# A change to a kernel

A Trainium2 kernel in raw Bass for eight cores. Each change is traced through the code before it is run; then its result is given, and at the end why.

## The inputs

From the reference program:

~~~python
D_MODEL = 1024
BATCH = 1
SEQ = 1024
DEPTH = 1
N_HEADS = 16
HEAD_DIM = 64
MIX_WIDTH = N_HEADS * HEAD_DIM
N_MIXERS = 2
SB_Q_BLOCK = 128
MOBA_BLOCK = 256
MOBA_TOPK = 3
MOBA_Q_CHUNK = 32
REL_BUCKETS = 32
REL_MAX_DIST = 128
LN_EPS = 1e-5
DEEPNORM_ALPHA = (2.0 * DEPTH) ** 0.25
DEEPNORM_BETA = (8.0 * DEPTH) ** -0.25
NEG_INF = -1e30
kernel_name = "hybrid_stickbreak_moba_deepnorm"
_drawn_inputs = setup_inputs
def setup_inputs(seed: int = 0) -> dict:
    key = jax.random.key(seed)
    kx, kin, kout, kg, kb, kr = jax.random.split(key, 6)
    x = jax.random.normal(kx, (BATCH, SEQ, D_MODEL), jnp.float32)
    w_in = jax.random.normal(kin, (DEPTH, D_MODEL, 4 * MIX_WIDTH), jnp.float32) * D_MODEL ** -0.5
    w_out = (jax.random.normal(kout, (DEPTH, MIX_WIDTH, D_MODEL), jnp.float32)
             * MIX_WIDTH ** -0.5 * DEEPNORM_BETA)
    ln_g = 1.0 + 0.02 * jax.random.normal(kg, (DEPTH, D_MODEL), jnp.float32)
    ln_b = 0.02 * jax.random.normal(kb, (DEPTH, D_MODEL), jnp.float32)
    rel_table = 0.2 * jax.random.normal(kr, (REL_BUCKETS, N_HEADS), jnp.float32)
    return {"x": x, "w_in": w_in, "w_out": w_out, "ln_g": ln_g, "ln_b": ln_b,
            "rel_table": rel_table}
def setup_inputs(seed=0):
    import zlib
    import numpy as np
    out = dict(_drawn_inputs(seed))
    spreads = {}
    factors = {}
    for name, (base, spread) in spreads.items():
        noise = np.random.default_rng([zlib.crc32(name.encode()), seed]).standard_normal(out[name].shape)
        drawn = base * np.exp(spread * noise) if base else spread * noise
        out[name] = __import__('jax').numpy.asarray(drawn.astype(out[name].dtype))
    for name, factor in factors.items():
        out[name] = (out[name] * factor).astype(out[name].dtype)
    return out
~~~

## The kernel

This version passes the check below. Parts that the changes do not touch are left out, as marked.

~~~python
from contextlib import ExitStack
import concourse.bass as bass
from concourse import mybir
F32 = mybir.dt.float32
F32R = mybir.dt.float32r
BF16 = mybir.dt.bfloat16
ALU = mybir.AluOpType
ACT = mybir.ActivationFunctionType
CORES = 8
P = 128
SEQ = 1024
DM = 1024
HEAD = 64
PAIRS = DM // (2 * HEAD)
KT = DM // P
ROWS = SEQ // CORES
LATE = ROWS // 2
HALF = SEQ // 2
QH = HALF // P
# ... lines 20 to 29 stand in the diff
PIECE_STARTS = (0, 2, 4)
PIECES = tuple(slice(a * P, b * P) for a, b in zip(PIECE_STARTS, (*PIECE_STARTS[1:], KT)))
PIECE_AFTER = {1: 1, 3: 2}
FIRST_ORDER = ((0, 0), (1, 0), (0, 1), (1, 1), (0, 2), (1, 2), (0, 3), (1, 3), (0, 4), (0, 5), (1, 4), (0, 6), (1, 5),
               (0, 7), (1, 6), (1, 7))
HALVES = (0, 1)
SAME_WEIGHTS = (0, 2, 1)
PROJ = (0, 1)
# ... lines 38 to 115 stand in the diff
        k_lo = sb("k_lo", [P, HALF], F32R)
        k_both = sb("k_both", [P, 2, HALF], F32R)
        q_diag = sb("q_diag", [P, 2, P], F32R)
# ... lines 119 to 126 stand in the diff
        wt1 = sb("wt1", [P, QH, 4, P], F32R)
        osum = sb("osum", [P, 2, ROWS])
        o_whole = sb("o_whole", [P, ROWS])
        gated = sb("gated", [P, ROWS])
        gated_hi = sb("gated_hi", [P, PAIRS, ROWS], F32R)
        gated_lo = sb("gated_lo", [P, PAIRS, ROWS], F32R)
        ident = sb("ident", [P, P])
        ident_r = sb("ident_r", [P, P], F32R)
        first = sb("first", [P, 1 + SEQ], BF16)
        stats = sb("stats", [P, 2, 6])
        moments = sb("moments", [P, 8])
# ... lines 138 to 152 stand in the diff
        x_lo_done = sem("x_lo_done")
        w_hi_done = [sem(f"w_hi_done_{n}") for n in ("qg", "k", "v")]
        w_split = [sem(f"w_split_{n}") for n in ("qg", "k", "v")]
        piece_split = sem("piece_split")
        cleared = sem("cleared")
        k_done = sem("k_done")
        v_done = sem("v_done")
        qg_done = sem("qg_done")
# ... lines 161 to 163 left out
        qg_split = sem("qg_split")
        k_hi_done = sem("k_hi_done")
        k_split = sem("k_split")
        v_hi_done = sem("v_hi_done")
        v_split = sem("v_split")
# ... lines 169 to 176 left out
        o_done = sem("o_done")
        o_moved = sem("o_moved")
        o_summed = sem("o_summed")
        o_added = sem("o_added")
        gated_parts = sem("gated_parts")
        gated_split = sem("gated_split")
        wo_hi_done = sem("wo_hi_done")
        wo_split = sem("wo_split")
        y_done = sem("y_done")
        res_hi_done = sem("res_hi_done")
        res_split = sem("res_split")
        chained = sem("chained")
        var_ready = sem("var_ready")
        root_done = sem("root_done")
        normed = sem("normed")
        stored = sem("stored")
# ... lines 193 to 222 stand in the diff
            engine.wait_ge(o_summed, 2 * p + 2)
            if p:
                engine.wait_ge(gated_parts, 2 * p)
            ops.tensor_tensor(o_whole[:, :], osum[:, 0, :], osum[:, 1, :], ALU.add).then_inc(o_added, 1)
            engine.wait_ge(o_added, p + 1)
            engine.wait_ge(qg_split, p + 1)
# ... lines 229 to 236 stand in the diff
        block = ctx.enter_context(nc.Block())
# ... lines 238 to 252 stand in the diff
                source = xT[n] if n < KT else xT_own
                sp.dma_start(x_raw[:, n % X_BUFS, :], source).then_inc(x_loaded[n % X_BUFS], 16)
            load_piece(0, 0)
            for h in HALVES:
                cols = slice(h * HALF, (h + 1) * HALF)
                sp.dma_start(x_raw[:, 0, cols], xT[0, :, cols]).then_inc(x0_loaded[h], 16)
            load_piece(1, 0)
# ... lines 260 to 292 stand in the diff
            sp.wait_ge(stored, 16 * len(STORES))
        @block.tensor
        def _(pe):
            def project_k(w_tiles, h, k, product, bank, last_product):
                w = w_tiles[product % 2][:, k * P:(k + 1) * P]
                x = (x_hi, x_hi, x_lo)[product][:, k, h * HALF:(h + 1) * HALF]
                last = k == KT - 1 and product == last_product
                mm = nc.tensor.matmul(ps[:, bank, :], w, x, start=(k == 0 and product == 0), stop=last)
                if last:
                    mm.then_inc(k_done, 1)
            def first_pairs():
                for p, k in FIRST_ORDER:
                    order = [(0, 0), (1, 0), (0, 1), (1, 1), (2, 0), (2, 1)] if k == 0 else (
                        [(product, h) for product in range(3) for h in HALVES])
                    for product, h in order:
                        if product == 0:
                            pe.wait_ge(x_hi_done, 1 + h if k == 0 else k + 2)
# ... lines 310 to 357 stand in the diff
                        x = (own_hi, own_hi, own_lo)[product][:, k, :]
                        w = (w_hi, w_lo, w_hi)[product][:, 2 * k * P:2 * (k + 1) * P]
                        last = k == KT - 1 and product == 2
                        mm = nc.tensor.matmul(ps[:, GB, 0:2 * P], x, w, start=(k == 0 and product == 0), stop=last)
                if piece == 1:
                    mm.then_inc(qg_done, 1)
            def turn_qg(p):
                if p == 0:
                    pe.wait_ge(consts_loaded, 32)
                else:
                    pe.wait_ge(qg_split, p)
# ... lines 369 to 371 left out
                mm.then_inc(qg_turned, 1)
            def scores(p, c):
                n = CHUNKS * p + c
                if c == 0:
                    pe.wait_ge(qg_split, p + 1)
                pe.wait_ge(k_split, n + 1)
# ... lines 378 to 389 left out
                mm.then_inc(z_done, 1)
            def turn(p, i):
                n = CHUNKS * p + i
                pe.wait_ge(w_ready, n + 1)
                if n >= 2:
                    pe.wait_ge(turned_split, n - 1)
                else:
                    pe.wait_ge(k_split, k_parts(1, n))
                for t in range(QH):
                    mm = nc.tensor.transpose(ps[:, turn_bank(p, i), t * P:(t + 1) * P], take[:, i, t * P:(t + 1) * P],
                                             ident[:, :])
                mm.then_inc(turned, 1)
# ... lines 402 to 423 stand in the diff
                for product in range(3):
                    g = (gated_hi, gated_hi, gated_lo)[product][:, e, :]
                    w = (wo_hi, wo_lo, wo_hi)[product][:, h, :]
                    last = e == OUT_ORDER[-1] and product == 2
                    mm = nc.tensor.matmul(ps[:, YB[h], :], g, w, start=(e == OUT_ORDER[0] and product == 0), stop=last)
                if last:
                    mm.then_inc(y_done, 1)
            def residual():
                pe.wait_ge(res_split, 1)
# ... lines 433 to 461 left out
        def _(act):
            def copy(dst, src):
                return nc.scalar.activation(dst, src, ACT.Copy)
            def x_high(n):
                act.wait_ge(x_loaded[n % X_BUFS], 16 * (n // X_BUFS + (1 if n % X_BUFS else 0)))
                dst = x_hi[:, n, :] if n < KT else own_hi[:, :, :].rearrange("p k q -> p (k q)")
# ... lines 468 to 484 stand in the diff
                    act.wait_ge(z_done, CHUNKS * p)
                bank = (TB if p == 1 else PROJ)[h]
                if h == 0:
                    copy(k_hi[:, :], ps[:, bank, :]).then_inc(k_hi_done, 1)
                else:
# ... lines 490 to 501 stand in the diff
                act.wait_ge(qg_done, p + 1)
                if p:
                    act.wait_ge(qg_turned, p)
                copy(qg[:, :], ps[:, GB, 0:2 * P]).then_inc(qg_copied, 1)
            def q_high(p):
                if p:
                    act.wait_ge(z_done, CHUNKS * p)
                    act.wait_ge(qg_split, p)
# ... lines 510 to 517 left out
                nc.scalar.activation(g_sig[:, :], ps[:, GB, 3 * P:4 * P], ACT.Sigmoid).then_inc(q_hi_done, 1)
            def sigmoids(p, c):
# ... lines 520 to 525 left out
                nc.scalar.activation(take[:, c, :], z, ACT.Sigmoid, scale=SCALE).then_inc(sigmoids_done, 1)
            def turned_high(p, i):
                act.wait_ge(turned, CHUNKS * p + i + 1)
                if p and i == 0:
                    act.wait_ge(o_done, 2 * p)
# ... lines 531 to 552 stand in the diff
            for h in HALVES:
                cols = slice(h * HALF, (h + 1) * HALF)
                act.wait_ge(x0_loaded[h], 16)
                copy(x_hi[:, 0, cols], x_raw[:, 0, cols]).then_inc(x_hi_done, 1)
            piece_high(1, 0)
# ... lines 558 to 567 stand in the diff
                elif step == "own":
# ... lines 569 to 580 stand in the diff
                    k_high(p, i)
                elif step == "v_read":
                    v_high(p, i)
                elif step == "turn_qg":
# ... lines 585 to 594 left out
        def _(dve):
            def x_low(n):
                dve.wait_ge(x_hi_done, n + 2)
                hi, lo = (x_hi[:, n, :], x_lo[:, n, :]) if n < KT else (
                    t[:, :, :].rearrange("p k q -> p (k q)") for t in (own_hi, own_lo))
                nc.vector.tensor_tensor(lo, x_raw[:, n % X_BUFS, :], hi.bitcast(F32),
                                        ALU.subtract).then_inc(x_lo_done, 1)
# ... lines 602 to 608 stand in the diff
                if h == 0:
                    dve.wait_ge(k_hi_done, CHUNKS * p + 1)
                    nc.vector.tensor_tensor(k_lo[:, :], ps[:, bank, :], k_hi[:, :].bitcast(F32),
                                            ALU.subtract).then_inc(k_split, 1)
                else:
                    for head in range(2):
                        dve.wait_ge(k_hi_done, CHUNKS * p + head + 2)
                        hi, lo = k_both[mine(head), head, :], k_both[mine(1 - head), head, :]
                        nc.vector.tensor_tensor(lo, ps[mine(head), bank, :], hi.bitcast(F32),
# ... lines 618 to 631 stand in the diff
                dve.wait_ge(sigmoids_done, n + 1)
                if n == 0:
                    dve.wait_ge(consts_loaded, 32)
                if c:
                    dve.wait_ge(carried, 2 * (p + 1))
                kept, at = keep[:, c, 0:HALF], first[:, 1 + HALF:]
                if c == 0:
                    kept, at = keep[:, 0, :], first[:, 0:1 + HALF]
                nc.vector.tensor_tensor_scan(kept, kept, at, 1.0 if c else 0.0, ALU.mult, ALU.max).then_inc(scanned, 1)
                dve.wait_ge(scanned, n + 1)
                if c == 0:
                    for head in range(2):
                        nc.vector.tensor_copy(keep[0:LATE, 1 + head, 0:1],
# ... lines 645 to 651 stand in the diff
            def turned_low(p, i):
                dve.wait_ge(turned_hi_done, CHUNKS * p + i + 1)
                hi, lo = turned_parts(i)
# ... lines 655 to 668 stand in the diff
            for h in HALVES:
                cols = slice(h * HALF, (h + 1) * HALF)
                dve.wait_ge(x_hi_done, h + 1)
                nc.vector.tensor_tensor(x_lo[:, 0, cols], x_raw[:, 0, cols], x_hi[:, 0, cols].bitcast(F32),
# ... lines 673 to 688 stand in the diff
                    x_low(KT)
                elif step == "k_read":
                    k_low(p, i)
                elif step == "turn_qg":
# ... lines 693 to 704 left out
            def chain(op, between=None):
# ... lines 706 to 709 left out
                dve.wait_ge(chained, steps[0])
# ... lines 711 to 717 left out
            dve.wait_ge(ln_loaded, 48)
# ... lines 719 to 729 left out
            chain(nc.vector.tensor_tensor(r, r, c, ALU.mult))
            for cols in STORES:
                nc.vector.scalar_tensor_tensor(y[:, cols], y[:, cols], r, ln_par[:, 1, cols], ALU.mult,
                                               ALU.add).then_inc(normed, 1)
# ... lines 734 to 750 stand in the diff
    import ml_dtypes
    import numpy as np
    from concourse.bass_utils import run_bass_kernel_spmd
    x, w_in, w_out = np.asarray(x), np.asarray(w_in), np.asarray(w_out)
    rows = x[0, ::-1]
    q, k, v, g = (w_in[0].reshape(KT, P, 4, PAIRS, P)[:, :, n].transpose(2, 1, 0, 3) for n in range(4))
    shared = {
# ... lines 758 to 764 stand in the diff
        "identity": np.eye(P, dtype=np.float32),
    }
    shared = {n: np.ascontiguousarray(a) for n, a in shared.items()}
    maps = []
    for core in range(CORES):
        own = rows[core::CORES]
        place = np.arange(LATE) * CORES + core + 1
        late = np.concatenate([place, place])[:, None] == np.arange(HALF + 1)
        both = np.concatenate([place - HALF, place])[:, None] == np.arange(HALF)
        first = np.concatenate([late, both], axis=1).astype(ml_dtypes.bfloat16)
# ... lines 775 to 788 left out
    for core in range(CORES):
        y[core::CORES] = np.asarray(r.results[core]["out_y"])
    return y.reshape(1, SEQ, DM)[:, ::-1]
~~~

## The check

Each version is built for the chip and then run in the instruction-level simulator with its race detector on. The run must end, and the outputs must be finite and agree with the reference within bounds. A version can fail by a data race, a semaphore race, a deadlock, NaN or inf, wrong values, a read of memory that it has not written, or a refusal by the build. The simulator fills memory that was never written with NaN and refuses most reads of bytes that still belong to an earlier tile.

## Change 1, to the kernel above

~~~diff
--- before.py
+++ after.py
@@ -20,10 +20,11 @@
 SCALE = float(HEAD) ** -0.5
 ALPHA = 2.0 ** 0.25
 EPS = 1e-5
-QG_, K_, V_ = range(3)
-GROUP = 2
-GROUPS = PAIRS // GROUP
-V_COLS = GROUP * P
+QG_, K_, V_, WO_ = range(4)
+FIRST = 2
+V_PAIRS = 4
+GROUPS = PAIRS // V_PAIRS
+V_COLS = V_PAIRS * P
 W_COLS = (slice(0, 2 * DM), slice(2 * DM, 3 * DM), slice(3 * DM, 3 * DM + KT * V_COLS))
 W_SIZE = W_COLS[V_].stop
 UNITS = tuple(tuple(slice(a, a + DM) for a in range(whole.start, whole.stop, DM)) for whole in W_COLS)
@@ -38,78 +39,80 @@
 ZB = (2, 3)
 GB = 4
 TB = (5, 6)
-OB = (7, GB)
+OB = 7
 YB = PROJ
 X_BUFS = 4
 WARM_UP = 36
 CHUNKS = 3
-V_READS = KT // 2
+K_AFTER_TILES = {2: (0, 6), 5: (1, 2), 6: (1, 6)}
+TILES_AFTER_K = {(0, 0): 0, (1, 0): 4, (1, 4): 5}
+RAWS = 2
+SILUS = 3
 OUT_ORDER = tuple(range(PAIRS))
 STORES = (slice(0, HALF), slice(HALF, 3 * DM // 4), slice(3 * DM // 4, DM))
 def schedule():
-    steps = [("first", 0, 0), ("k_read", 0, 0), ("k_read", 0, 1), ("own", 0, 0), ("split_w", 0, (QG_, 0)),
-             ("split_w", 0, (QG_, 1)), ("split_w", 2, (K_, 0)), ("v", 0, 0), ("v", 0, 1), ("v_read", 0, 0),
-             ("v", 0, 2), ("qg", 0, 0), ("qg", 0, 1), ("v", 0, 3), ("turn_qg", 0, 0), ("v_read", 0, 1),
-             ("split_w", 1, (QG_, 0)), ("split_w", 1, (QG_, 1)), ("v", 0, 4), ("z", 0, 0), ("z", 0, 1), ("v", 0, 5),
-             ("v_read", 0, 2), ("z", 0, 2), ("k_read", 1, 0), ("k_read", 1, 1), ("qg", 1, 0), ("qg", 1, 1),
-             ("split_w", 2, (QG_, 0)), ("split_w", 2, (QG_, 1)), ("v", 0, 6), ("turn_qg", 1, 0), ("turn_w", 0, 0),
-             ("turn_read", 0, 0), ("v", 0, 7), ("v_read", 0, 3), ("turn_w", 0, 1), ("turn_read", 0, 1),
-             ("turn_w", 0, 2), ("turn_read", 0, 2), ("split_w", 1, (V_, 0)), ("split_w", 1, (V_, 1))]
-    steps += [("k", 2, (0, 0)), *values(0), ("gate", 0, 0), ("z", 1, 0), ("k", 2, (0, 1)), ("z", 1, 1), ("z", 1, 2),
-              ("qg", 2, 0), ("qg", 2, 1), ("split_w", 3, (QG_, 0)), ("split_w", 3, (QG_, 1)), ("k", 2, (1, 0)),
-              ("turn_qg", 2, 0), ("turn_w", 1, 0), ("turn_read", 1, 0), ("k_read", 2, 0), ("k", 2, (1, 1)),
-              ("k_read", 2, 1), ("turn_w", 1, 1), ("turn_read", 1, 1), ("turn_w", 1, 2), ("turn_read", 1, 2),
-              ("split_w", 3, (K_, 0)), ("z", 2, 0), ("v", 1, 0), *values(1), ("gate", 1, 0), ("z", 2, 1), ("z", 2, 2),
-              ("v", 1, 1), ("v_read", 1, 0), ("v", 1, 2), ("v", 1, 3), ("v_read", 1, 1)]
-    for p in range(3, PAIRS - 1):
-        o, g = p - 1, p // GROUP
-        next_qg = [("split_w", p + 1, (QG_, 0)), ("split_w", p + 1, (QG_, 1))]
-        next_k = [("split_w", p + 1, (K_, 0))]
-        if p % GROUP == 0:
-            steps += [("qg", p, 0), ("z", o, 1), ("qg", p, 1), ("z", o, 2)] + next_qg
-            steps += [("k", p, (0, 0)), ("k", p, (0, 1)), ("k_read", p, 0), ("turn_w", o, 0), ("turn_read", o, 0),
-                      ("turn_qg", p, 0), ("k", p, (1, 0)), ("turn_w", o, 1), ("turn_read", o, 1), ("turn_w", o, 2),
-                      ("turn_read", o, 2), ("k", p, (1, 1)), ("k_read", p, 1), *values(o), ("gate", o, 0)] + next_k
-            steps += [("z", p, 0), ("v", g, 0), ("z", p, 1), ("z", p, 2), ("v", g, 1), ("v_read", g, 0),
-                      ("v", g, 2), ("v", g, 3), ("v_read", g, 1)]
-        else:
-            steps += [("qg", p, 0), ("qg", p, 1)] + next_qg
-            steps += [("v", g, 4), ("turn_w", o, 0), ("turn_read", o, 0), ("v", g, 5), ("v_read", g, 2),
-                      ("turn_w", o, 1), ("turn_read", o, 1), ("turn_w", o, 2), ("turn_read", o, 2),
-                      ("turn_qg", p, 0), ("v", g, 6), ("v", g, 7), ("v_read", g, 3)]
-            steps += [("split_w", g + 1, (V_, 0)), ("split_w", g + 1, (V_, 1))]
-            steps += [("k", p, (0, 0)), ("values", o, 0), ("o_read", o, 0), ("k", p, (0, 1)), ("k_read", p, 0),
-                      ("values", o, 1), ("o_read", o, 1), ("gate", o, 0)]
-            steps += [("k", p, (1, 0)), ("k", p, (1, 1)), ("k_read", p, 1)] + next_k + [("z", p, 0)]
-    p, o, g = PAIRS - 1, PAIRS - 2, GROUPS - 1
-    steps += [("qg", p, 0), ("qg", p, 1), ("split_wo", 0, 0), ("split_wo", 1, 0), ("k", p, (0, 0)), ("turn_w", o, 0),
-              ("turn_read", o, 0), ("turn_qg", p, 0), ("k", p, (0, 1)), ("k_read", p, 0), ("turn_w", o, 1),
-              ("turn_read", o, 1), ("turn_w", o, 2), ("turn_read", o, 2), ("k", p, (1, 0)), ("split_wo", 3, 0),
-              ("k", p, (1, 1)), ("k_read", p, 1), ("split_wo", 4, 0), ("v", g, 4), ("z", p, 0), ("v", g, 5),
-              ("v_read", g, 2), ("z", p, 1), ("z", p, 2), ("split_wo", 2, 0), ("v", g, 6), ("split_wo", 5, 0),
-              ("turn_w", p, 0), ("v", g, 7), ("v_read", g, 3), ("turn_w", p, 1), ("split_wo", 6, 0), ("out", 0, 0),
-              ("out", 1, 0), ("values", o, 0), ("values", o, 1), ("turn_read", p, 0), ("turn_read", p, 1),
-              ("o_read", o, 0), ("o_read", o, 1), ("gate", o, 0), ("split_wo", 7, 0), ("out", 0, 1), ("out", 1, 1),
-              ("out", 2, 0), ("out", 2, 1), ("turn_w", p, 2), ("turn_read", p, 2), ("out", 3, 0), ("out", 3, 1),
-              *values(p), ("gate", p, 0), ("out", 4, 0), ("out", 4, 1), ("residual", 0, 0), ("out", 5, 0),
-              ("out", 5, 1), ("out", 6, 0), ("out", 7, 0), ("out", 6, 1), ("out", 7, 1)]
+    def split(n, part):
+        return [("split_w", n, (part, u)) for u in range(len(UNITS[part]))]
+    def turn(p, *chunks):
+        return [(step, p, i) for i in chunks for step in ("turn_w", "turn_read")]
+    def tile(g, kt):
+        return [("v", g, kt), ("v_read", g, kt)]
+    first_v = split(0, V_)
+    steps = [("first", 0, 0), *first_v[:3], ("k_read", 0, 0), ("k_read", 0, 1), first_v[3], ("own", 0, 0),
+             *split(0, QG_), *split(2, K_)]
+    steps += [*tile(0, 0), *tile(0, 1), ("qg", 0, 0), ("qg", 0, 1), *split(1, QG_), ("v", 0, 2), ("turn_qg", 0, 0),
+              ("v_read", 0, 2), *tile(0, 3), ("z", 0, 0), ("z", 0, 1), *tile(0, 4), ("z", 0, 2), ("k_read", 1, 0),
+              ("k_read", 1, 1), ("qg", 1, 0), ("qg", 1, 1), *split(2, QG_), *tile(0, 5), ("turn_qg", 1, 0),
+              *turn(0, 0, 1, 2), *tile(0, 6), ("z", 1, 0), ("z", 1, 1), *tile(0, 7), ("z", 1, 2)]
+    steps += [("k", 2, (0, 0)), ("qg", 2, 0), ("qg", 2, 1), *split(3, QG_), *values(0), ("gate", 0, 0),
+              ("k", 2, (0, 1)), ("k_read", 2, 0), ("turn_qg", 2, 0), *turn(1, 0), ("k", 2, (1, 0)), *turn(1, 1, 2),
+              ("split_w", 1, (V_, 0)), ("k", 2, (1, 1)), ("k_read", 2, 1), *values(1), ("gate", 1, 0), *split(3, K_),
+              ("z", 2, 0)]
+    for p in range(3, V_PAIRS + 1):
+        o = p - 1
+        steps += [("qg", p, 0), ("z", o, 1), ("qg", p, 1), ("z", o, 2), *split(p + 1, QG_), ("k", p, (0, 0)),
+                  ("k", p, (0, 1)), ("k_read", p, 0), *turn(o, 0), ("turn_qg", p, 0), ("k", p, (1, 0)), *turn(o, 1, 2),
+                  ("split_w", 1, (V_, 1 if p == 3 else 3)), ("k", p, (1, 1)), ("k_read", p, 1), *values(o),
+                  ("gate", o, 0), *split(p + 1, K_)] + [("split_w", 1, (V_, 2))] * (p == 3) + [("z", p, 0)]
+    steps += [("v", 1, 0), ("z", 4, 1), ("z", 4, 2), ("v_read", 1, 0), *tile(1, 1), ("qg", 5, 0), ("qg", 5, 1),
+              *split(6, QG_), *tile(1, 2), *tile(1, 3), *turn(4, 0, 1, 2), ("turn_qg", 5, 0), ("k", 5, (0, 0)),
+              ("k", 5, (0, 1)), ("k_read", 5, 0), ("k", 5, (1, 0)), ("k", 5, (1, 1)), ("k_read", 5, 1), *split(6, K_),
+              *tile(1, 4), ("z", 5, 0), *tile(1, 5), ("z", 5, 1), ("z", 5, 2), ("qg", 6, 0), ("qg", 6, 1),
+              *split(7, QG_), *tile(1, 6), ("turn_qg", 6, 0), *tile(1, 7)]
+    steps += [("k", 6, (0, 0)), *values(4), ("gate", 4, 0), ("split_wo", 0, 0), ("k", 6, (0, 1)), ("k_read", 6, 0),
+              *turn(5, 0), ("k", 6, (1, 0)), *turn(5, 1, 2), ("split_wo", 1, 0), ("k", 6, (1, 1)), ("k_read", 6, 1),
+              *values(5), ("gate", 5, 0), *split(7, K_), ("z", 6, 0)]
+    steps += [("qg", 7, 0), ("z", 6, 1), ("qg", 7, 1), ("z", 6, 2), ("split_wo", 2, 0), ("k", 7, (0, 0)),
+              ("k", 7, (0, 1)), ("k_read", 7, 0), *turn(6, 0), ("turn_qg", 7, 0), ("split_wo", 3, 0), ("k", 7, (1, 0)),
+              *turn(6, 1, 2), ("split_wo", 4, 0), ("k", 7, (1, 1)), ("k_read", 7, 1), ("z", 7, 0), *values(6),
+              ("gate", 6, 0), ("z", 7, 1), ("z", 7, 2), ("split_wo", 5, 0)]
+    steps += [("out", 0, 0), ("out", 0, 1), ("out", 1, 0), ("out", 1, 1), ("out", 2, 0), ("out", 2, 1), *turn(7, 0, 1),
+              ("out", 3, 0), ("out", 3, 1), *turn(7, 2), ("split_wo", 6, 0), ("res", 0, 0), ("out", 4, 0), ("out", 4, 1),
+              *values(7), ("gate", 7, 0), ("split_wo", 7, 0), ("residual", 0, 0), ("out", 5, 0), ("out", 5, 1),
+              ("out", 6, 0), ("out", 6, 1), ("out", 7, 0), ("out", 7, 1)]
     return steps
 def values(p):
     return [("values", p, 0), ("values", p, 1), ("o_read", p, 0), ("o_read", p, 1)]
 STEPS = schedule()
+RING = [(K_, 0, 0), (V_, 0, 0)] + [(WO_, n, 0) if step == "split_wo" else (i[0], n, i[1]) for step, n, i in STEPS
+                                   if step == "split_wo" or step == "split_w" and n]
+RING_AT = {item: at for at, item in enumerate(RING)}
 def stick_breaking_rows(nc, xT, xT_own, x_own, w_qg, w_k, w_v, w_out, ln_g, ln_b, identity, first_key, out):
     with ExitStack() as ctx:
+        starts = {}
         def sb(name, shape, dt=F32):
+            starts[name] = -(-nc.sbuf_base // 32) * 32
             return ctx.enter_context(nc.sbuf_tensor(name, shape, dt))
+        def over(name, home, column, shape):
+            return nc.alloc_sbuf_tensor_at(name, shape, F32, offset=starts[home] + 4 * column)
         def sem(name):
             return ctx.enter_context(nc.semaphore(name))
         ps = ctx.enter_context(nc.psum_tensor("ps", [P, 8, HALF], F32))
-        x_raw = sb("x_raw", [P, X_BUFS, SEQ])
         x_hi = sb("x_hi", [P, KT, SEQ], F32R)
         x_lo = sb("x_lo", [P, KT, SEQ], F32R)
         own_hi = sb("own_hi", [P, KT, ROWS], F32R)
         own_lo = sb("own_lo", [P, KT, ROWS], F32R)
-        w_raw = sb("w_raw", [P, W_SIZE])
+        w_raw = sb("w_raw", [P, RAWS, DM])
         w_hi = sb("w_hi", [P, W_SIZE], F32R)
         w_lo = sb("w_lo", [P, W_SIZE], F32R)
         k_hi = sb("k_hi", [P, HALF], F32R)
@@ -119,8 +122,8 @@
         q_own = sb("q_own", [P, 2, 2, P], F32R)
         qg = sb("qg", [P, 2 * P])
         g_sig = sb("g_sig", [P, ROWS])
-        silu = sb("silu", [P, 2, ROWS])
-        vv = sb("vv", [P, KT, 2 * GROUP, 2 * HEAD], F32R)
+        silu = sb("silu", [P, SILUS, ROWS])
+        vv = sb("vv", [P, KT, 2 * V_PAIRS, 2 * HEAD], F32R)
         keep = sb("keep", [P, CHUNKS, 1 + HALF])
         take = sb("take", [P, CHUNKS, HALF])
         wt0 = sb("wt0", [P, QH, 2, P], F32R)
@@ -138,15 +141,22 @@
         vv_cols = vv[:, :, :, :].rearrange("p k h d -> p (k h d)")
         take_cols = take[:, :, :].rearrange("p c k -> p (c k)")
         k1_raw, k1_hi, k1_lo = take_cols[:, 0:DM], vv_cols[:, 0:DM], vv_cols[:, DM:2 * DM]
-        ln_par = x_raw[:, 1:3, :]
-        res = x_raw[:, 3, :]
-        y = x_raw[:, 0, :]
+        x_raw = over("x_raw", "vv", (KT - X_BUFS) * DM, [P, X_BUFS, SEQ])
+        v1_raw, v2_raw = (over(f"v{u}_raw", "vv", (u + 1) * DM, [P, DM]) for u in (1, 2))
+        v3_raw, qg0_raw = (over(name, "wt1", at * DM, [P, DM]) for at, name in enumerate(("v3_raw", "qg0_raw")))
+        qg1_raw = over("qg1_raw", "wt0", 0, [P, DM])
+        early_raw = {(V_, 1): v1_raw[:, :], (V_, 2): v2_raw[:, :], (V_, 3): v3_raw[:, :], (QG_, 0): qg0_raw[:, :],
+                     (QG_, 1): qg1_raw[:, :]}
+        ln_par = over("ln_par", "x_hi", DM, [P, 2, DM])
+        res_raw = over("res_raw", "x_hi", 3 * DM, [P, DM])
+        y = over("y", "x_lo", DM, [P, DM])
+        res = res_raw[:, :]
         res_hi, res_lo = (t[:, :, :].rearrange("p k q -> p (k q)") for t in (own_hi, own_lo))
         x0_loaded = [sem(f"x0_loaded{h}") for h in HALVES]
         x_loaded = [sem(f"x_loaded{b}") for b in range(X_BUFS)]
-        w_loaded = [[sem(f"w_loaded_{n}{u}") for u in range(len(units))] for n, units in zip(("qg", "k", "v"), UNITS)]
-        piece_loaded = [[sem(f"piece_loaded{p}{n}") for n in range(len(PIECES))] for p in range(GROUP)]
-        wo_loaded = [sem(f"wo_loaded{e}") for e in range(PAIRS)]
+        raw_loaded = [sem(f"raw_loaded{slot}") for slot in range(RAWS)]
+        early_loaded = {key: sem(f"early_loaded_{('qg', 'k', 'v')[key[0]]}{key[1]}") for key in early_raw}
+        piece_loaded = [[sem(f"piece_loaded{p}{n}") for n in range(len(PIECES))] for p in range(FIRST)]
         consts_loaded = sem("consts_loaded")
         ln_loaded = sem("ln_loaded")
         x_hi_done = sem("x_hi_done")
@@ -193,30 +203,44 @@
         def k_parts(p, h):
             return CHUNKS * p + (1, CHUNKS)[h]
         def hi_count(part, n, u):
-            return len(UNITS[part]) * n + u + 1 if part != K_ else n + 1 + GROUP * (len(PIECES) - 1)
+            return len(UNITS[part]) * n + u + 1 if part != K_ else n + 1 + FIRST * (len(PIECES) - 1)
         def wait_split(engine, part, n, u):
-            if part == K_ and n < GROUP:
-                engine.wait_ge(piece_split, GROUP * (len(PIECES) - 1) + n + 1)
+            if part == WO_:
+                engine.wait_ge(wo_split, WO_ORDER.index(n) + 1)
+            elif part == K_ and n < FIRST:
+                engine.wait_ge(piece_split, FIRST * (len(PIECES) - 1) + n + 1)
             else:
-                engine.wait_ge(w_split[part], n - GROUP + 1 if part == K_ else len(UNITS[part]) * n + u + 1)
+                engine.wait_ge(w_split[part], n - FIRST + 1 if part == K_ else len(UNITS[part]) * n + u + 1)
         def wo_parts(e):
-            if e < 3 or e == 7:
-                at = min(e, 3) * DM
-                return [halves(t[:, at:at + DM]) for t in (w_hi, w_lo)]
-            return [t[:, 2 * (e - 3):2 * (e - 3) + 2, 0:HALF] for t in (x_hi, x_lo)]
-        def wo_raw(e):
-            n = WO_PLACE.get(e, e)
-            return w_raw[:, n * DM:(n + 1) * DM]
+            if e == 7:
+                return [halves(t[:, 0, :]) for t in (x_hi, x_lo)]
+            cols = (*UNITS[V_], *UNITS[QG_], *UNITS[K_])[e]
+            return [halves(t[:, cols]) for t in (w_hi, w_lo)]
+        def raw_of(part, n, u):
+            if n == 0 and (part, u) in early_raw:
+                return early_raw[part, u]
+            return w_raw[:, RING_AT[part, n, u] % RAWS, :]
         def halves(ap):
             return ap.rearrange("p (h c) -> p h c", h=2)
+        def raw_sem(part, n, u):
+            if n == 0 and (part, u) in early_raw:
+                return early_loaded[part, u]
+            return raw_loaded[RING_AT[part, n, u] % RAWS]
+        def wait_raw(engine, part, n, u):
+            if n == 0 and (part, u) in early_raw:
+                engine.wait_ge(early_loaded[part, u], 16)
+            else:
+                at = RING_AT[part, n, u]
+                engine.wait_ge(raw_loaded[at % RAWS], 16 * (at // RAWS + at % RAWS))
         def turned_parts(i):
             tile, slot = ((wt0, 0), (wt1, 0), (wt1, 2))[i]
             return tile[:, :, slot, :], tile[:, :, slot + 1, :]
         def turn_bank(p, i):
             return TB[(CHUNKS * p + i) % 2]
         def value_tiles(j):
-            tiles = vv[:, 2 * j:2 * j + 2, :, :].rearrange("p k h d -> p (k h) d")
-            return tiles[:, :, 0:HEAD], tiles[:, :, HEAD:2 * HEAD]
+            return vv[:, j, :, 0:HEAD], vv[:, j, :, HEAD:2 * HEAD]
+        def o_cols(head):
+            return slice(2 * ROWS * head, 2 * ROWS * (head + 1))
         def mine(head):
             return slice(head * HEAD, (head + 1) * HEAD)
         def gate(engine, ops, p):
@@ -229,8 +253,8 @@
             if p:
                 engine.wait_ge(gated_split, p)
             o = o_whole[:, :]
-            ops.tensor_tensor(gated[:, :], o, silu[:, p % 2, :], ALU.mult).then_inc(gated_parts, 1)
-            ops.tensor_tensor(gated_hi[:, p, :], o, silu[:, p % 2, :], ALU.mult).then_inc(gated_parts, 1)
+            ops.tensor_tensor(gated[:, :], o, silu[:, p % SILUS, :], ALU.mult).then_inc(gated_parts, 1)
+            ops.tensor_tensor(gated_hi[:, p, :], o, silu[:, p % SILUS, :], ALU.mult).then_inc(gated_parts, 1)
             engine.wait_ge(gated_parts, 2 * p + 2)
             ops.tensor_tensor(gated_lo[:, p, :], gated[:, :], gated_hi[:, p, :].bitcast(F32),
                               ALU.subtract).then_inc(gated_split, 1)
@@ -238,15 +262,11 @@
         @block.sync
         def _(sp):
             def load_piece(p, n):
-                raw = k1_raw if p else w_raw[:, W_COLS[K_]]
+                raw = k1_raw if p else raw_of(K_, 0, 0)
                 sp.dma_start(raw[:, PIECES[n]], w_k[p, :, PIECES[n]]).then_inc(piece_loaded[p][n], 16)
-            def load_w(n, part):
-                before = GROUP - 1 if part == K_ and n == GROUP else n - 1
+            def load_w(n, part, u):
                 source = (w_qg, w_k, w_v)[part]
-                for u, cols in enumerate(UNITS[part]):
-                    if before >= 0:
-                        wait_split(sp, part, before, u)
-                    sp.dma_start(w_raw[:, cols], source[n, :, u * DM:(u + 1) * DM]).then_inc(w_loaded[part][u], 16)
+                sp.dma_start(raw_of(part, n, u), source[n, :, u * DM:(u + 1) * DM]).then_inc(raw_sem(part, n, u), 16)
             def load_x(n):
                 if n >= X_BUFS:
                     sp.wait_ge(x_lo_done, n - X_BUFS + 2)
@@ -260,33 +280,27 @@
             for n in range(1, KT):
                 load_x(n)
                 if n in PIECE_AFTER:
-                    for p in range(GROUP):
+                    for p in range(FIRST):
                         load_piece(p, PIECE_AFTER[n])
-            load_w(0, V_)
+            for u in range(len(UNITS[V_])):
+                load_w(0, V_, u)
             load_x(KT)
-            load_w(0, QG_)
+            for u in range(len(UNITS[QG_])):
+                load_w(0, QG_, u)
             sp.dma_start(ident[:, :], identity).then_inc(consts_loaded, 16)
             sp.dma_start(first[:, :], first_key).then_inc(consts_loaded, 16)
-            load_w(GROUP, K_)
-            load_w(1, QG_)
-            load_w(1, V_)
-            for p in range(GROUP, PAIRS):
-                load_w(p, QG_)
-                if p > GROUP:
-                    load_w(p, K_)
-                if p % GROUP and p < PAIRS - 1:
-                    load_w(p // GROUP + 1, V_)
-            sp.wait_ge(x_lo_done, KT + 2)
+            for at in range(RAWS, len(RING)):
+                part, n, u = RING[at]
+                wait_split(sp, *RING[at - RAWS])
+                if part == WO_:
+                    sp.dma_start(raw_of(part, n, u), w_out[n]).then_inc(raw_sem(part, n, u), 16)
+                else:
+                    load_w(n, part, u)
+            sp.wait_ge(k_done, 2 * PAIRS)
+            sp.wait_ge(v_done, KT * GROUPS)
             sp.dma_start(ln_par[:, 0, :], ln_g.broadcast_to([P, DM])).then_inc(ln_loaded, 16)
             sp.dma_start(ln_par[:, 1, :], ln_b.broadcast_to([P, DM])).then_inc(ln_loaded, 16)
             sp.dma_start(res, x_own).then_inc(ln_loaded, 16)
-            for e in (3, 4, 0, 1, 2, 5, 6, 7):
-                if e < 5:
-                    part, u = ((QG_, 0), (QG_, 1), (K_, 0), (V_, 0), (V_, 1))[e]
-                    wait_split(sp, part, (GROUPS if part == V_ else PAIRS) - 1, u)
-                else:
-                    sp.wait_ge(wo_split, WO_ORDER.index(WO_PLACE[e]) + 1)
-                sp.dma_start(wo_raw(e), w_out[e]).then_inc(wo_loaded[e], 16)
             for n, cols in enumerate(STORES):
                 sp.wait_ge(normed, n + 1)
                 sp.dma_start(out[:, cols], y[:, cols]).then_inc(stored, 16)
@@ -310,48 +324,42 @@
                         if product == 2:
                             pe.wait_ge(x_lo_done, 1 + h if k == 0 else k + 2)
                         if k in PIECE_STARTS and product < 2:
-                            pe.wait_ge(piece_split if product else w_hi_done[K_], GROUP * PIECE_STARTS.index(k) + p + 1)
+                            pe.wait_ge(piece_split if product else w_hi_done[K_], FIRST * PIECE_STARTS.index(k) + p + 1)
                         w = (k1_hi, k1_lo) if p else (w_hi[:, W_COLS[K_]], w_lo[:, W_COLS[K_]])
                         project_k(w, h, k, product, (TB if p else PROJ)[h], 2)
             def keys(p, h, piece):
                 if piece == 0:
                     wait_split(pe, K_, p, 0)
-                    if p == PAIRS - 1:
-                        pe.wait_ge(v_split, V_READS * (GROUPS - 1) + h + 1)
-                    elif p % GROUP or p == GROUP:
-                        pe.wait_ge(v_split, V_READS * ((p - 1) // GROUP) + 2 + h + 1)
+                    if p in K_AFTER_TILES:
+                        g, kt = K_AFTER_TILES[p]
+                        pe.wait_ge(v_split, KT * g + kt + h + 1)
                     else:
                         pe.wait_ge(k_split, k_parts(p - 1, h))
                 for k in range(piece * KT // 2, (piece + 1) * KT // 2):
                     for product in SAME_WEIGHTS:
                         project_k((w_hi[:, W_COLS[K_]], w_lo[:, W_COLS[K_]]), h, k, product, PROJ[h], SAME_WEIGHTS[-1])
             def project_v(g, kt):
-                if kt in (0, 2):
-                    pe.wait_ge(k_split, k_parts(GROUP * g, kt // 2))
-                elif kt in (4, 6):
-                    pe.wait_ge(v_split, V_READS * g + kt // 2 - 1)
-                    if g == GROUPS - 1:
-                        pe.wait_ge(k_split, k_parts(PAIRS - 1, kt // 2 - 2))
-                at = kt % 2 * V_COLS
+                if (g, kt - kt % 2) in TILES_AFTER_K:
+                    pe.wait_ge(k_split, k_parts(TILES_AFTER_K[g, kt - kt % 2], kt % 2))
+                else:
+                    pe.wait_ge(v_split, KT * g + kt - 1)
                 for k in range(KT):
-                    if kt == 0 and k % (KT // 2) == 0:
-                        wait_split(pe, V_, g, k // (KT // 2))
+                    if kt == 0 and k % 2 == 0:
+                        wait_split(pe, V_, g, k // 2)
                     start = W_COLS[V_].start + k * V_COLS
                     for product in range(3):
                         x = (x_hi, x_hi, x_lo)[product][:, k, kt * P:(kt + 1) * P]
                         w = (w_hi, w_lo, w_hi)[product][:, start:start + V_COLS]
-                        mm = nc.tensor.matmul(ps[:, PROJ[kt // 2 % 2], at:at + V_COLS], x, w,
-                                              start=(k == 0 and product == 0), stop=(k == KT - 1 and product == 2))
-                if kt % 2:
-                    mm.then_inc(v_done, 1)
+                        mm = nc.tensor.matmul(ps[:, PROJ[kt % 2], :], x, w, start=(k == 0 and product == 0),
+                                              stop=(k == KT - 1 and product == 2))
+                mm.then_inc(v_done, 1)
             def project_qg(p, piece):
                 if piece == 0:
                     if p == 0:
                         pe.wait_ge(x_lo_done, KT + 2)
                     else:
                         pe.wait_ge(qg_copied, p)
-                    if p >= 2:
-                        pe.wait_ge(o_summed, 2 * p - 2)
+                        pe.wait_ge(qg_split, p)
                 wait_split(pe, QG_, p, piece)
                 for k in range(piece * KT // 2, (piece + 1) * KT // 2):
                     for product in range(3):
@@ -402,22 +410,21 @@
             def values(p, head):
                 pe.wait_ge(turned_split, CHUNKS * p + 2 + head)
                 if head == 0:
-                    pe.wait_ge(v_split, V_READS * (p // GROUP + 1))
+                    pe.wait_ge(v_split, KT * (p // V_PAIRS + 1))
                     if p:
-                        pe.wait_ge(o_summed, 2 * p - 1)
-                else:
-                    pe.wait_ge(qg_split, min(p + 2, PAIRS))
-                whole = ps[:, OB[head], 0:2 * ROWS].rearrange("p (b s q) -> p b s q", b=2, s=2)
+                        pe.wait_ge(o_summed, 2 * p)
+                cols = o_cols(head)
+                whole = ps[:, OB, cols].rearrange("p (b s q) -> p b s q", b=2, s=2)
                 for n, kt in enumerate([*range(QH, KT), *range(QH)]):
                     if kt >= QH:
-                        o, w = ps[:, OB[head], 0:2 * ROWS], wt1[:, kt - QH, 2 * head:2 * head + 2, :]
+                        o, w = ps[:, OB, cols], wt1[:, kt - QH, 2 * head:2 * head + 2, :]
                     else:
                         o, w = whole[:, :, 0, :], wt0[:, kt, :, mine(head)]
-                    mm = nc.tensor.matmul(o, vv[:, kt, p % GROUP * 2 + head, :], w, start=(n == 0), stop=(n == KT - 1))
+                    mm = nc.tensor.matmul(o, vv[:, kt, p % V_PAIRS * 2 + head, :], w, start=(n == 0), stop=(n == KT - 1))
                 mm.then_inc(o_done, 1)
             def output(e, h):
                 if e == OUT_ORDER[0]:
-                    pe.wait_ge(v_split, V_READS * GROUPS - 1 + h)
+                    pe.wait_ge(k_split, k_parts(PAIRS - 1, h))
                 pe.wait_ge(gated_split, e + 1)
                 pe.wait_ge(wo_split, WO_ORDER.index(e) + 1)
                 wo_hi, wo_lo = wo_parts(e)
@@ -468,17 +475,17 @@
                 copy(dst, x_raw[:, n % X_BUFS, :]).then_inc(x_hi_done, 1)
             def piece_high(p, n):
                 act.wait_ge(piece_loaded[p][n], 16)
-                raw, hi = (k1_raw, k1_hi) if p else (t[:, W_COLS[K_]] for t in (w_raw, w_hi))
+                raw, hi = (k1_raw, k1_hi) if p else (raw_of(K_, 0, 0), w_hi[:, W_COLS[K_]])
                 copy(hi[:, PIECES[n]], raw[:, PIECES[n]]).then_inc(w_hi_done[K_], 1)
             def w_high(n, part, u):
-                act.wait_ge(w_loaded[part][u], 16 * (n + 1 - (GROUP if part == K_ else 0)))
+                wait_raw(act, part, n, u)
                 if part == QG_ and n:
                     act.wait_ge(qg_done, n)
                 elif part == K_:
-                    act.wait_ge(k_done, 2 * (n if n > GROUP else 1))
+                    act.wait_ge(k_done, 2 * (n if n > FIRST else 1))
                 elif part == V_ and n:
-                    act.wait_ge(v_done, V_READS * n)
-                copy(w_hi[:, UNITS[part][u]], w_raw[:, UNITS[part][u]]).then_inc(w_hi_done[part], 1)
+                    act.wait_ge(v_done, KT * n)
+                copy(w_hi[:, UNITS[part][u]], raw_of(part, n, u)).then_inc(w_hi_done[part], 1)
             def k_high(p, h):
                 act.wait_ge(k_done, 2 * p + h + 1)
                 if p:
@@ -490,12 +497,12 @@
                     for head in range(2):
                         copy(k_both[mine(head), head, :], ps[mine(head), bank, :]).then_inc(k_hi_done, 1)
             def v_high(g, j):
-                act.wait_ge(v_done, V_READS * g + j + 1)
+                act.wait_ge(v_done, KT * g + j + 1)
                 if j == 0:
                     if g:
-                        act.wait_ge(o_done, 2 * GROUP * g)
+                        act.wait_ge(o_done, 2 * V_PAIRS * g)
                     else:
-                        act.wait_ge(k_done, 2 * GROUP)
+                        act.wait_ge(k_done, 2 * FIRST)
                 src = ps[:, PROJ[j % 2], :].rearrange("p (n d) -> p n d", d=HEAD)
                 copy(value_tiles(j)[0], src).then_inc(v_hi_done, 1)
             def copy_qg(p):
@@ -531,22 +538,21 @@
                 src = ps[:, turn_bank(p, i), :].rearrange("p (t q) -> p t q", t=QH)
                 copy(turned_parts(i)[0], src).then_inc(turned_hi_done, 1)
             def move_o(p, head):
-                act.wait_ge(o_done, 2 * p + head + 1)
+                act.wait_ge(o_done, 2 * p + 2)
                 if p:
                     act.wait_ge(o_added, p)
                 other = mine(1 - head)
-                src = ps[other, OB[head], 0:2 * ROWS].rearrange("p (b q) -> p b q", b=2)
+                src = ps[other, OB, o_cols(head)].rearrange("p (b q) -> p b q", b=2)
                 copy(osum[mine(head), :, :], src).then_inc(o_moved, 1)
             def wo_high(e):
-                act.wait_ge(wo_loaded[e], 16)
-                if e < 2:
+                wait_raw(act, WO_, e, 0)
+                if e < 4:
+                    act.wait_ge(v_done, KT * GROUPS)
+                elif e < 6:
                     act.wait_ge(qg_done, PAIRS)
-                elif e == 7:
-                    act.wait_ge(v_done, V_READS * GROUPS)
                 else:
-                    act.wait_ge(v_done, V_READS * (GROUPS - 1) + 2)
-                    act.wait_ge(k_done, 2 * PAIRS - (0 if e == 2 else 1))
-                copy(wo_parts(e)[0], halves(wo_raw(e))).then_inc(wo_hi_done, 1)
+                    act.wait_ge(k_done, 2 * PAIRS)
+                copy(wo_parts(e)[0], halves(raw_of(WO_, e, 0))).then_inc(wo_hi_done, 1)
             act.wait_ge(cleared, 1)
             nc.scalar.activation(g_sig[:, 0:1], keep[:, 0, 0:1], ACT.Sigmoid)
             piece_high(0, 0)
@@ -558,10 +564,8 @@
             for n in range(1, KT):
                 x_high(n)
                 if n in PIECE_AFTER:
-                    for p in range(GROUP):
+                    for p in range(FIRST):
                         piece_high(p, PIECE_AFTER[n])
-            for u in range(2):
-                w_high(0, V_, u)
             for step, p, i in STEPS:
                 if step == "split_w":
                     w_high(p, *i)
@@ -569,12 +573,12 @@
                     x_high(KT)
                 elif step == "split_wo":
                     wo_high(p)
-                    if p == WO_ORDER[1]:
-                        act.wait_ge(ln_loaded, 48)
-                        act.wait_ge(consts_loaded, 32)
-                        act.wait_ge(qg_done, PAIRS)
-                        copy(ident_r[:, :], ident[:, :])
-                        nc.scalar.activation(res_hi, res, ACT.Copy, scale=ALPHA).then_inc(res_hi_done, 1)
+                elif step == "res":
+                    act.wait_ge(ln_loaded, 48)
+                    act.wait_ge(consts_loaded, 32)
+                    act.wait_ge(qg_done, PAIRS)
+                    copy(ident_r[:, :], ident[:, :])
+                    nc.scalar.activation(res_hi, res, ACT.Copy, scale=ALPHA).then_inc(res_hi_done, 1)
                 elif step == "qg" and i == 1:
                     copy_qg(p)
                 elif step == "k_read":
@@ -602,7 +606,7 @@
             def w_low(n, part, u):
                 dve.wait_ge(w_hi_done[part], hi_count(part, n, u))
                 cols = UNITS[part][u]
-                nc.vector.tensor_tensor(w_lo[:, cols], w_raw[:, cols], w_hi[:, cols].bitcast(F32),
+                nc.vector.tensor_tensor(w_lo[:, cols], raw_of(part, n, u), w_hi[:, cols].bitcast(F32),
                                         ALU.subtract).then_inc(w_split[part], 1)
             def k_low(p, h):
                 bank = (TB if p == 1 else PROJ)[h]
@@ -618,14 +622,14 @@
                                                 ALU.subtract).then_inc(k_split, 1)
             def q_low(p):
                 dve.wait_ge(q_hi_done, p + 1)
-                if p >= 2:
-                    dve.wait_ge(gated_parts, 2 * (p - 1))
+                if p >= SILUS:
+                    dve.wait_ge(gated_parts, 2 * (p - SILUS + 1))
                 for head in range(2):
                     src, hi = ps[mine(head), GB, 2 * P:3 * P], q_own[mine(head), head, 0, :].bitcast(F32)
                     nc.vector.tensor_tensor(q_diag[mine(head), 1, mine(head)], src[:, 0:LATE], hi[:, 0:LATE],
                                             ALU.subtract)
                     nc.vector.tensor_tensor(q_own[mine(head), head, 1, :], src, hi, ALU.subtract)
-                nc.vector.tensor_tensor(silu[:, p % 2, :], ps[:, GB, 3 * P:4 * P], g_sig[:, :],
+                nc.vector.tensor_tensor(silu[:, p % SILUS, :], ps[:, GB, 3 * P:4 * P], g_sig[:, :],
                                         ALU.mult).then_inc(qg_split, 1)
             def weights(p, c):
                 n = CHUNKS * p + c
@@ -645,7 +649,7 @@
                                               keep[mine(head), 0, HALF:]).then_inc(carried, 1)
                 nc.vector.tensor_tensor(take[:, c, :], take[:, c, :], keep[:, c, 0:HALF], ALU.mult).then_inc(w_ready, 1)
             def v_low(g, j):
-                dve.wait_ge(v_hi_done, V_READS * g + j + 1)
+                dve.wait_ge(v_hi_done, KT * g + j + 1)
                 hi, lo = value_tiles(j)
                 src = ps[:, PROJ[j % 2], :].rearrange("p (n d) -> p n d", d=HEAD)
                 nc.vector.tensor_tensor(lo, src, hi.bitcast(F32), ALU.subtract).then_inc(v_split, 1)
@@ -655,14 +659,14 @@
                 src = ps[:, turn_bank(p, i), :].rearrange("p (t q) -> p t q", t=QH)
                 nc.vector.tensor_tensor(lo, src, hi.bitcast(F32), ALU.subtract).then_inc(turned_split, 1)
             def sum_o(p, head):
-                dve.wait_ge(o_moved, 2 * p + head + 1)
+                dve.wait_ge(o_moved, 2 * p + 2)
                 o = osum[mine(head), :, :]
-                src = ps[mine(head), OB[head], 0:2 * ROWS].rearrange("p (b q) -> p b q", b=2)
+                src = ps[mine(head), OB, o_cols(head)].rearrange("p (b q) -> p b q", b=2)
                 nc.vector.tensor_tensor(o, src, o, ALU.add).then_inc(o_summed, 1)
             def wo_low(e):
                 dve.wait_ge(wo_hi_done, WO_ORDER.index(e) + 1)
                 hi, lo = wo_parts(e)
-                nc.vector.tensor_tensor(lo, halves(wo_raw(e)), hi.bitcast(F32), ALU.subtract).then_inc(wo_split, 1)
+                nc.vector.tensor_tensor(lo, halves(raw_of(WO_, e, 0)), hi.bitcast(F32), ALU.subtract).then_inc(wo_split, 1)
             nc.vector.memset(keep[:, :, 0:1], 0.0)
             nc.vector.memset(q_diag[:, :, :].bitcast(F32), 0.0).then_inc(cleared, 1)
             nc.vector.memset(q_own[:, :, 1, :].bitcast(F32), 0.0).then_inc(cleared, 1)
@@ -673,16 +677,14 @@
                                         ALU.subtract).then_inc(x_lo_done, 1)
             for n in range(1, KT):
                 x_low(n)
-            for u in range(2):
-                w_low(0, V_, u)
             dve.wait_ge(cleared, 2)
             for step, p, i in STEPS:
                 if step == "split_wo":
                     wo_low(p)
-                    if p == WO_ORDER[1]:
-                        dve.wait_ge(res_hi_done, 1)
-                        nc.vector.scalar_tensor_tensor(res_lo, res, ALPHA, res_hi.bitcast(F32), ALU.mult,
-                                                       ALU.subtract).then_inc(res_split, 1)
+                elif step == "res":
+                    dve.wait_ge(res_hi_done, 1)
+                    nc.vector.scalar_tensor_tensor(res_lo, res, ALPHA, res_hi.bitcast(F32), ALU.mult,
+                                                   ALU.subtract).then_inc(res_split, 1)
                 elif step == "split_w":
                     w_low(p, *i)
                 elif step == "own":
@@ -734,17 +736,16 @@
         @block.gpsimd
         def _(pool):
             def piece_low(p, n):
-                pool.wait_ge(w_hi_done[K_], GROUP * n + p + 1)
-                raw, hi, lo = (k1_raw, k1_hi, k1_lo) if p else (t[:, W_COLS[K_]] for t in (w_raw, w_hi, w_lo))
+                pool.wait_ge(w_hi_done[K_], FIRST * n + p + 1)
+                raw, hi, lo = (k1_raw, k1_hi, k1_lo) if p else (raw_of(K_, 0, 0), w_hi[:, W_COLS[K_]], w_lo[:, W_COLS[K_]])
                 nc.gpsimd.tensor_tensor(lo[:, PIECES[n]], raw[:, PIECES[n]], hi[:, PIECES[n]].bitcast(F32),
                                         ALU.subtract).then_inc(piece_split, 1)
             for n in range(len(PIECES)):
-                for p in range(GROUP):
+                for p in range(FIRST):
                     piece_low(p, n)
             for step, p, i in STEPS:
                 if step == "gate" and p < PAIRS - 1:
                     gate(pool, nc.gpsimd, p)
-WO_PLACE = {5: 0, 6: 1, 7: 2}
 WO_ORDER = [p for step, p, _ in STEPS if step == "split_wo"]
 def kernel(x, w_in, w_out, ln_g, ln_b, rel_table):
     import concourse.bacc as bacc
@@ -758,7 +759,7 @@
         "xT": rows.T.reshape(KT, P, SEQ),
         "w_qg": np.concatenate([q, g], axis=3).reshape(PAIRS, P, 2 * DM),
         "w_k": k.reshape(PAIRS, P, DM),
-        "w_v": v.reshape(GROUPS, GROUP, P, KT, P).transpose(0, 2, 3, 1, 4).reshape(GROUPS, P, KT * V_COLS),
+        "w_v": v.reshape(GROUPS, V_PAIRS, P, KT, P).transpose(0, 2, 3, 1, 4).reshape(GROUPS, P, KT * V_COLS),
         "w_out": w_out[0].reshape(PAIRS, P, DM),
         "ln_g": np.asarray(ln_g),
         "ln_b": np.asarray(ln_b),
~~~

### Trace

Step 1. Hunks in order.
- Constants: `V_PAIRS = 4`, so GROUPS=2, V_COLS=512, W_SIZE=7168; `WO_` added. OB becomes bank 7 alone. New STEPS, RING, `over` overlays.
- Allocations: x_raw, ln_par, res and y become overlays; w_raw becomes two DM slots; w_hi, w_lo, vv and silu grow.
- Semaphores: raw_loaded and early_loaded replace w_loaded and wo_loaded.
- Helpers: wait_split, wo_parts, raw_of, wait_raw, value_tiles, o_cols.
- gate and q_low: silu modulo 3.
- sync: ring loads, then ln loads behind k_done and v_done.
- PE: waits in keys, project_v, project_qg, values and output.
- ACT, DVE, Pool: the same renames, and a separate "res" step. Host: w_v regrouped.

Step 2. Space, in bytes per partition. x_hi and x_lo 65536, own 8192, w_raw 8192, w_hi and w_lo 57344, k_hi and k_lo 4096, k_both 4096, q_diag 1024, q_own 2048, qg 1024, g_sig 512, silu 1536, vv 32768, keep 6176 padded, take 6144, wt0 4096, wt1 8192, osum 1024, o_whole and gated 1024, gated parts 8192, identities 1024, first 2080, stats and moments 96. The total is 224416. The Trainium skill's SBUF page gives 224 KiB active (229376) and about 208 KiB after the DMA scratch. The earlier version needed 4608 less, 219808, already above 212992, so the full 16 KiB of scratch is evidently not deducted here. The new total is under 229376 by 4960, before whatever is deducted.

Step 3. Do the overlays collide? vv has 8192 columns. k1_hi and k1_lo take 0 to 2047, v1_raw 2048 to 3071, v2_raw 3072 to 4095, x_raw 4096 to 8191: disjoint. wt1 has 2048 columns for v3_raw and qg0_raw; wt0 has 1024 for qg1_raw. Value tile j writes columns 1024j onward. Tile 0 waits `k_done, 2 * FIRST` = 4, after both pairs read k1. Tiles 2 and 3 cover v1_raw and v2_raw; PE's tile 0 waited for all four V splits before its v_done. Tile 4 covers x_raw slot 0, last read by x_low(KT); `pe.wait_ge(x_lo_done, KT + 2)` in qg(0,0) precedes v(0,4) on PE. turned_high(0,0) writes wt0 after PE passed wait_split(QG_,0,1). Every overlay reader is covered through PE.

Step 4. Ring counts. RING starts (K,0,0), (V,0,0), (K,2,0), (QG,1,0), (QG,1,1). wait_raw for at=1 gives 16*(0+1)=16; at=2 gives 16*(1+0)=16, since slot 0's first content was counted on piece_loaded; at=3 gives 32. These match. Reuse: at=2 waits piece_split 4+0+1=5, the third piece of pair 0. At=3 waits w_split[V]≥1. Each split follows the ACT read of the same raw, so both readers are finished, and only one DMA per `raw_loaded` semaphore is in flight. The tail is K7, WO2 to WO7; WO7 waits wo_split 6 (WO5), whose step stands before "res". The later ln loads, which "res" needs, do not depend on "res".

Step 5. Are the split orders consistent with counts? V group 1 units come 0, then 1 and 2 at p=3, then 3 at p=4: in order, as hi_count 4n+u+1 assumes. K runs 2 to 7, QG 0 to 7. w_high(QG,n) waits qg_done n, and every split(n) follows qg(n-1,1) in STEPS. w_high(K,3) waits k_done 6, after k(2,(1,1)). V units 1024 wide hold two k rows of 512, matching `wait_split(pe, V_, g, k // 2)`. The host transpose yields (group, P, KT, pair, P), matching column order.

Step 6. Banks 0 and 1. Tiles (0,0) and (0,1) wait k_parts(0,h) = 1, 3. Tile 2 waits v_split 1, tile 7 waits 6. keys(2,h) waits 7+h, the readers of tiles 6 and 7. keys 3 and 4 wait on the preceding pair. (1,0) and (1,1) wait on pair 4; keys 5 wait 11+h after tiles 2 and 3; (1,4) and (1,5) wait on pair 5; (1,6) waits v_split 13; keys 6 wait 15+h; keys 7 wait on pair 6; output waits k_parts(7,h). Each names the bank's last readers, ACT then DVE.

Step 7. Bank 7 now holds both heads, columns 0:256 and 256:512. Does head 1's start destroy head 0? The Trainium skill's PSUM page says a starting matmul clears bits, not data, and head 0's group is finished by then. Collision: move_o waits o_done 2p+2, so no read overlaps PE; sum_o waits o_moved 2p+2, so DVE starts after both ACT copies; values(p+1) waits o_summed 2(p+1). Serial throughout.

Step 8. Bank 4. values no longer touches it. project_qg(p) waits qg_copied p and qg_split p, so pair p-1's q and gate reads are over; turn_qg(p-1) precedes qg(p) in every section, such as turn_qg(6) before qg(7,0). No cycle.

Step 9. silu. q_low(3) waits gated_parts 2, the gate of pair 0, the former owner of slot 0; q_low(7) waits 10, gate 4. Those gates stand earlier in STEPS.

Step 10. Order that could deadlock. turned_high(p,0) needs o_done 2p: values(p-1) precedes turn(p,0) for all p, including values(6) before turn(7). k_read(p) needs z(p-1,2): z(4,2) precedes k 5, z(6,2) precedes k 7. v_high(1,0) needs o_done 8: values(3) ends the p=4 pass, before v(1,0). values(4) needs v_split 16: tile (1,7) precedes it. z(p,0) follows turn_qg(p) and turn(p-1,2) everywhere. Some sigmoid and score waits are left out; the order printed remains chunk by chunk.

Step 11. Late overlays. wo 0 to 3 go to V units after v_done 16; 4 and 5 to QG units after qg_done 8; 6 to the K unit and 7 to x_hi/x_lo row 0 after k_done 16, with v_done 16 already met on ACT. ln_par (x_hi rows 1, 2) and res (row 3) load behind `k_done, 2 * PAIRS` and `v_done, KT * GROUPS`. y is x_lo row 1, written in the final norm, after those reads. res_hi into own_hi waits qg_done 8, then own_lo follows res_hi_done. WO_ORDER is 0 to 7, out(e) follows split_wo(e) and gate(e), and residual follows "res".

Step 12. Operand rules: matmul outputs stay at 512 columns or fewer in one bank; value_tiles is [P,8,64] against src [P,8,64]; Pool touches SBUF only. The PE dispatch is left out, but it already passes over split steps.

Step 13. No fault stands. The riskiest new access is the value tiles written over x_raw inside vv, closed by `pe.wait_ge(x_lo_done, KT + 2)`. What remains is risk in the space margin and in the placing of overlays by `starts`. The forecast is a pass.

Verdict before the run: it passes the check (chance of passing: 86 in 100).

### Result

The version passed the check. It also gave the right result on a Trainium2 chip.

## Why change 1 passed

A near version failed with a data race:

~~~text
PsumBankConflict: PSUM bank conflict (core 0): DVE READ(ps) and the earlier Activation READ(ps) both use PSUM bank 7, partitions 0-31, and nothing orders them: the earlier instruction is Activation instruction #78 and engine DVE is only synchronized with Activation instructions through #77.
Prior Instruction I-2017 : ACT Activation wait:S[o_done]>=2 out=[dt.float32@osum_set+16384:[[256, 64], [1, 256]]] in=[dt.float32@ps_set+3840:[[4096, 64], [1, 256]], 0, 1, 0] func=ActivationFunctionType.Copy  update:S[o_moved]++1
[cut]
~~~

From that version to this one:

~~~diff
--- before.py
+++ after.py
@@ -95,6 +95,6 @@
     return [("values", p, 0), ("values", p, 1), ("o_read", p, 0), ("o_read", p, 1)]
 STEPS = schedule()
-RING = [(K_, 0, 0), (V_, 0, 0)] + [(i[0], n, i[1]) for step, n, i in STEPS if step == "split_w" and n] + [
-    (WO_, n, 0) for step, n, _ in STEPS if step == "split_wo"]
+RING = [(K_, 0, 0), (V_, 0, 0)] + [(WO_, n, 0) if step == "split_wo" else (i[0], n, i[1]) for step, n, i in STEPS
+                                   if step == "split_wo" or step == "split_w" and n]
 RING_AT = {item: at for at, item in enumerate(RING)}
 def stick_breaking_rows(nc, xT, xT_own, x_own, w_qg, w_k, w_v, w_out, ln_g, ln_b, identity, first_key, out):
@@ -660,5 +660,5 @@
                 nc.vector.tensor_tensor(lo, src, hi.bitcast(F32), ALU.subtract).then_inc(turned_split, 1)
             def sum_o(p, head):
-                dve.wait_ge(o_moved, 2 * p + head + 1)
+                dve.wait_ge(o_moved, 2 * p + 2)
                 o = osum[mine(head), :, :]
                 src = ps[mine(head), OB, o_cols(head)].rearrange("p (b q) -> p b q", b=2)
~~~

The change puts both heads' outputs in one bank. `OB = (7, GB)` becomes `OB = 7`, with head 1 beside head 0 at `o_cols(head)`. Two ScalarE copies and two VectorE sums then read that bank, and each head's sum reads the partitions that the other head's copy reads. Disjoint columns give no protection: the PSUM page says any two engines on one bank and 32-partition quadrant collide, two reads included.

The line that keeps it right is `dve.wait_ge(o_moved, 2 * p + 2)` in `sum_o`: no sum starts until both copies of the pair are done. `move_o` waits `o_done, 2 * p + 2`, and the next `values` waits `o_summed, 2 * p`, so PE, ScalarE and VectorE take the bank in turn.

The near version waited `2 * p + head + 1`. For pair 0, head 0 that is 1, satisfied by the first copy. Its message names an Activation copy waiting `S[o_done]>=2` and reading `ps_set+3840`, which is 7·512 + 256: head 1's columns, 64 partitions from 0. The VectorE READ is `sum_o(0, 0)`: on VectorE only `sum_o` reads bank 7, head 0's sum reads partitions 0 to 63, and every later head 0 sum waits for at least three copies. It was ordered only through Activation #77. The other line that differs puts `RING` in the order of `STEPS`; it sets the order of loads, and the message does not concern it. In the passing kernel before the change the same early wait was harmless, since head 1 lay in bank `GB`.

The trace in hindsight. Step 7 decided it: it took `move_o`, `sum_o` and `values` in turn and found that VectorE starts after both ScalarE copies, the order whose absence failed the near version. Step 13 ranked the value tiles over `x_raw` as riskier; the near run shows bank 7 breaking, while that overlay has no failing run.

A false detail, in step 10: "values(3) ends the p=4 pass". That pass ends with `("z", p, 0)`, after the gate and the K split; `values(3)` still precedes `v(1,0)`, so the conclusion holds. Another is in step 3, "after both pairs read k1": only pair 1 reads `k1_hi` and `k1_lo`, pair 0 reads the K columns of `w_hi` and `w_lo`. The count 4 on `k_done` still comes after pair 1's reads.

The recount of step 2 gives 224416 bytes, 4960 under 229376; the build's acceptance shows that the full 16 KiB of scratch is not deducted here. Step 10 left the score and sigmoid waits unseen, and the pass shows no deadlock in the run.

To carry over. When a change moves two accumulators from separate PSUM banks into one, recheck every per-half wait between engines that read them: reads of disjoint columns by two engines still conflict on the same bank and quadrant.
